# A change to a kernel

A Trainium2 kernel in Tile. Each change is traced through the code before it is run; then its result is given, and at the end why.

## The inputs

From the reference program:

~~~python
D_MODEL = 1024
BATCH = 1
SEQ = 256
DEPTH = 1
D_MIX = D_MODEL
D_A = D_MIX // 2
D_B = D_MIX - D_A
HEAD_CH = 64
N_HEADS_A = D_A // HEAD_CH
N_HEADS_B = D_B // HEAD_CH
CONV_A_WIDTH = 3
CONV_B_WIDTH = 31
D_IN = 3 * D_A + 2 * D_B
N_GROUPS = 4
EXPERTS_PER_GROUP = 8
N_EXPERTS = N_GROUPS * EXPERTS_PER_GROUP
TOP_K_IN_GROUP = 2
D_EXPERT = D_MODEL // 2
EPS = 1e-6
kernel_name = "hybrid_shortconv_conformer_hmoe_encoder"
_drawn_inputs = setup_inputs
def setup_inputs(seed: int = 0) -> dict:
    key = jax.random.key(seed)
    ks = jax.random.split(key, 20)
    f32 = jnp.float32
    nrm = lambda k, shape, scale: jax.random.normal(k, shape, f32) * scale
    L = DEPTH
    return {
        "x": jax.random.normal(ks[0], (BATCH, SEQ, D_MODEL), f32),
        "norm_mix_g": 1.0 + nrm(ks[1], (L, D_MODEL), 0.02),
        "w_in": nrm(ks[2], (L, D_MODEL, D_IN), D_MODEL ** -0.5),
        "conv_a_w": nrm(ks[3], (L, CONV_A_WIDTH, D_A), CONV_A_WIDTH ** -0.5),
        "conv_b_w": nrm(ks[4], (L, CONV_B_WIDTH, D_B), CONV_B_WIDTH ** -0.5),
        "conv_b_bias": nrm(ks[5], (L, D_B), 0.02),
        "ln_b_g": 1.0 + nrm(ks[6], (L, D_B), 0.02),
        "ln_b_b": nrm(ks[7], (L, D_B), 0.02),
        "beta_a": 1.0 + nrm(ks[8], (L, D_A), 0.02),
        "beta_b": 1.0 + nrm(ks[9], (L, D_B), 0.02),
        "w_out": nrm(ks[10], (L, D_MIX, D_MODEL), D_MIX ** -0.5),
        "norm_ffn_g": 1.0 + nrm(ks[11], (L, D_MODEL), 0.02),
        "w_route_group": nrm(ks[12], (L, D_MODEL, N_GROUPS), D_MODEL ** -0.5),
        "b_route_group": nrm(ks[13], (L, N_GROUPS), 0.01),
        "w_route_expert": nrm(ks[14], (L, D_MODEL, N_EXPERTS), D_MODEL ** -0.5),
        "b_route_expert": nrm(ks[15], (L, N_EXPERTS), 0.01),
        "w1": nrm(ks[16], (L, N_EXPERTS, D_MODEL, D_EXPERT), D_MODEL ** -0.5),
        "w3": nrm(ks[17], (L, N_EXPERTS, D_MODEL, D_EXPERT), D_MODEL ** -0.5),
        "w2": nrm(ks[18], (L, N_EXPERTS, D_EXPERT, D_MODEL), D_EXPERT ** -0.5),
        "norm_final_g": 1.0 + nrm(ks[19], (D_MODEL,), 0.02),
    }
def setup_inputs(seed=0):
    import zlib
    import numpy as np
    out = dict(_drawn_inputs(seed))
    spreads = {}
    factors = {'ln_b_g': 3.265,
     'ln_b_b': 3.61,
     'beta_a': 3.465,
     'beta_b': 3.23,
     'norm_ffn_g': 2.863,
     'b_route_group': 8.0,
     'b_route_expert': 4.232,
     'norm_final_g': 2.838}
    for name, (base, spread) in spreads.items():
        noise = np.random.default_rng([zlib.crc32(name.encode()), seed]).standard_normal(out[name].shape)
        drawn = base * np.exp(spread * noise) if base else spread * noise
        out[name] = __import__('jax').numpy.asarray(drawn.astype(out[name].dtype))
    for name, factor in factors.items():
        out[name] = (out[name] * factor).astype(out[name].dtype)
    return out
~~~

## The kernel

This version passes the check below. Parts that the changes do not touch are left out, as marked.

~~~python
from contextlib import ExitStack
import concourse.bass as bass
import concourse.tile as tile
from concourse import mybir
from concourse.bass import ds
from concourse.masks import make_identity
from concourse._compat import with_exitstack
FT = mybir.dt.float32
FR = mybir.dt.float32r
BF = mybir.dt.bfloat16
I32 = mybir.dt.int32
U32 = mybir.dt.uint32
AF = mybir.ActivationFunctionType
OP = mybir.AluOpType
AX = mybir.AxisListType
PSUM = bass.MemoryType.PSUM
P = 128
T = 256
D = 1024
KD = D // P
CM = 512
NB = CM // P
E_ALL = 32
GRP = 4
EPG = E_ALL // GRP
F = 512
KF = F // P
CAP = 64
EPS = 1e-6
NEG = -1e30
BIG = 1024.0
RING = 22
WA, WB = 3, 31
HALO = (WB - 1) // 2
@with_exitstack
def encoder_kernel(ctx, tc, x, norm_mix_g, w_in, conv_a_w, conv_b_w, conv_b_bias, ln_b_g, ln_b_b,
# ... lines 37 to 39 left out
    PE, V, S, G = nc.tensor, nc.vector, nc.scalar, nc.gpsimd
    ring = ctx.enter_context(tc.tile_pool(name="ring", bufs=1))
    cst = ctx.enter_context(tc.tile_pool(name="cst", bufs=1))
    pacc = ctx.enter_context(tc.tile_pool(name="pacc", bufs=1, space=PSUM))
    ps = ctx.enter_context(tc.tile_pool(name="ps", bufs=2, space=PSUM))
    mixctx = ExitStack()
    mx = mixctx.enter_context(tc.tile_pool(name="mx", bufs=1))
    ctx.enter_context(tc.manual_schedule())
    stream = []
    w_in_v = w_in[0].rearrange("(p k) c -> p k c", k=KD)
    COL = {"i": 0, "b": 1, "c": 2, "v": 3, "g": 4}
# ... lines 51 to 54 left out
    for name in "cib":
        c0 = COL[name] * CM
        for h in range(2):
            stream.append((("in", name, h), w_in_v[:, 4 * h:4 * h + 4, c0:c0 + CM]))
    w_out_v = w_out[0].rearrange("(b p) d -> p b d", p=P)
    for j in range(4):
        stream.append((("out", j), w_out_v[:, 2 * j:2 * j + 2, :]))
    w1_v = w1[0].rearrange("e (p k) f -> e p k f", k=KD)
    w3_v = w3[0].rearrange("e (p k) f -> e p k f", k=KD)
    w2_v = w2[0].rearrange("e (p k) d -> e p k d", k=KF)
    NP = E_ALL // 2
    W = {"w1": (w1_v, 4), "w3": (w3_v, 4), "w2": (w2_v, 2)}
    seq = [(pr, nm) for pr in range(NP - 2) for nm in ("w1", "w3", "w2")]
    seq += [(pr, nm) for pr in (NP - 2, NP - 1) for nm in ("w1", "w3")] + [(NP - 2, "w2")]
    for pr, nm in seq:
        wv, n = W[nm]
        for h in range(2):
            for e in (2 * pr, 2 * pr + 1):
                stream.append(((nm, e, h), wv[e][:, n * h:n * (h + 1), :]))
    for c, c0, n in ((0, 0, 512), (1, 512, 256), (2, 768, 256)):
        for e in (E_ALL - 2, E_ALL - 1):
            stream.append((("w2", e, c), w2_v[e][:, :, c0:c0 + n]))
    tiles, owner = {}, {}
    free = [(0, n) for n in range(RING)]
    order, halves = [1000], {}
    nxt = [0]
    def slot(key, dt=FT, name="wt"):
        free.sort()
        owner[key] = free.pop(0)[1]
        return ring.tile([P, 2048], dt, name=name, tag=f"w{owner[key]}")
    def done(*keys, rank=None):
        for key in keys:
            order[0] += 1
            free.append((rank or order[0], owner.pop(key)))
    def both(*keys):
        return [(w, key) for key in keys for w in ("hi", "lo")]
    def fill(upto=None, spare=0):
        while nxt[0] < (len(stream) if upto is None else upto):
            key, src = stream[nxt[0]]
            if key[2:] == (2,):
                tv = halves[key[1]][:, 1]
            elif len(free) <= spare:
                break
            elif src.shape[2] == 256 and key[0] == "w2":
                halves[key[1]] = slot(key).rearrange("p (h a b) -> p h a b", h=2, a=KF)
                tv = halves[key[1]][:, 0]
            else:
                tv = slot(key).rearrange("p (a b) -> p a b", a=src.shape[1])
            nc.sync.dma_start(out=tv, in_=src)
            tiles[key] = tv
            nxt[0] += 1
    NPR = WB + WA + 5
    R_B, R_A, R_BIAS, R_LG, R_LB, R_BA, R_BB = 0, WB, WB + WA, WB + WA + 1, WB + WA + 2, WB + WA + 3, WB + WA + 4
    vb = mx.tile([P, NB, T], FT, name="vb")
# ... lines 109 to 115 left out
    g1 = cst.tile([P, KD], FT, name="g1")
    S.dma_start(out=g1, in_=norm_mix_g.rearrange("o (p k) -> (o p) k", k=KD))
    S.dma_start(out=prow[0:WB], in_=conv_b_w[0])
    S.dma_start(out=prow[R_A:R_A + WA], in_=conv_a_w[0])
    S.dma_start(out=prow[R_BA:R_BA + 1], in_=beta_a)
    S.dma_start(out=prow[R_BB:R_BB + 1], in_=beta_b)
    x1 = cst.tile([P, 2, D], FT, name="x1")
# ... lines 123 to 129 left out
    epst = cst.tile([P, 1], FT, name="epst")
    V.memset(epst, EPS)
    warm = cst.tile([P, 1], FT, name="warm")
    S.activation(warm, epst, AF.Sqrt)
    ident = cst.tile([P, P], FT, name="ident")
    make_identity(nc, ident)
    NR = 8 + E_ALL
    g2 = cst.tile([P, KD], FT, name="g2")
    g2r = mx.tile([KD, P], FT, name="g2r")
    wr = cst.tile([P, KD, NR], FT, name="wr")
    brow = cst.tile([1, NR], FT, name="brow")
    V.memset(wr[:, :, GRP:8], 0.0)
    V.memset(brow[:, GRP:8], NEG)
    fill(10)
    nc.sync.dma_start(out=g2, in_=norm_ffn_g.rearrange("o (p k) -> (o p) k", k=KD))
    gf8 = cst.tile([KD, P], FT, name="gf8")
# ... lines 146 to 148 left out
    nc.sync.dma_start(out=wr[:, :, 8:NR], in_=w_route_expert[0].rearrange("(k p) r -> p k r", k=KD))
    nc.sync.dma_start(out=brow[:, 0:GRP], in_=b_route_group)
    nc.sync.dma_start(out=brow[:, 8:NR], in_=b_route_expert)
    fill(14)
    onesd = cst.tile([P, P], FT, name="onesd")
    V.memset(onesd, 1.0 / CM)
    hsel = cst.tile([P, 2], FT, name="hsel")
    V.memset(hsel, 0.0)
    for a in range(2):
        V.memset(hsel[64 * a:64 * a + 64, a:a + 1], 1.0 / 64.0)
    onerow = cst.tile([1, P], FT, name="onerow")
    V.memset(onerow, 1.0)
    ones_bf = cst.tile([P, P], BF, name="ones_bf")
    V.memset(ones_bf, 1.0)
    tri = cst.tile([P, P], BF, name="tri")
# ... lines 164 to 166 left out
    iota = cst.tile([P, CAP], FT, name="iota")
    G.iota(iota, pattern=[[1, CAP]], base=0, channel_multiplier=0, allow_small_or_imprecise_dtypes=True)
    ioe = cst.tile([P, E_ALL], FT, name="ioe")
    G.iota(ioe, pattern=[[1, E_ALL]], base=0, channel_multiplier=0, allow_small_or_imprecise_dtypes=True)
    gid = cst.tile([P, GRP, EPG], FT, name="gid")
    G.iota(gid, pattern=[[1, GRP], [0, EPG]], base=0, channel_multiplier=0,
           allow_small_or_imprecise_dtypes=True)
    def acc_tiles():
        return [[pacc.tile([P, 512], FT, name=f"acc{a}{b}", tag=f"acc{a}{b}") for b in range(2)]
                for a in range(2)]
    ntmp = [0]
    def tmp():
        ntmp[0] += 1
        return s2[:, ntmp[0] % 8]
    hT = mx.tile([P, KD, T], FT, name="hT")
    ca, y, xT = hT[:, 0:NB], hT[:, NB:], hT
    ss = cst.tile([P, 2], FT, name="ss")
    r1 = cst.tile([P, 2], FT, name="r1")
    pt = [t for row in acc_tiles() for t in row]
    prb = ps.tile([P, T], FT, name="prb", tag="mm")
    for _ in range(14):
# ... lines 188 to 194 left out
    S.activation(r1, ss, AF.Sqrt, bias=epst, scale=1.0 / D)
    V.reciprocal(r1, r1)
    for h in range(2):
        PE.transpose(prb[:, h * P:(h + 1) * P], r1[:, h:h + 1].to_broadcast([P, P]), ident)
    S.copy(rb, prb)
    for k in range(KD):
        V.scalar_tensor_tensor(hT[:, k], pt[k // 2][:, (k % 2) * T:(k % 2) * T + T], g1[:, k:k + 1], rb,
                               op0=OP.mult, op1=OP.mult)
    G.memset(ub[:, :, 0:HALO], 0.0)
    G.memset(ub[:, :, T + HALO:], 0.0)
    for ua in uab:
        G.memset(ua[:, 0:1], 0.0)
        G.memset(ua[:, T + 1:], 0.0)
    xhi = slot("xhi", FR, "xhi").rearrange("p (k t) -> p k t", k=KD)
    xlo = slot("xlo", FR, "xlo").rearrange("p (k t) -> p k t", k=KD)
    hi, lo = {}, {}
    def split_hi(key):
        w = tiles[key]
        h_ = slot(("hi", key), FR, "whi").rearrange("p (a b) -> p a b", a=w.shape[1])
        S.copy(h_, w)
        hi[key] = h_
    def split_lo(key, rank, eng=G):
        w = tiles.pop(key)
        l_ = slot(("lo", key), FR, "wlo").rearrange("p (a b) -> p a b", a=w.shape[1])
        eng.tensor_tensor(l_, w, hi[key].bitcast(FT), op=OP.subtract)
        lo[key] = l_
        done(key, rank=rank)
    NPJ = [0]
    def proj(name, b, between=None):
        NPJ[0] += 1
        p = ps.tile([P, T], FT, name="pj", tag=("h", "mm")[NPJ[0] % 2])
        if name in "gv":
            n = [("in", name, b // 2)] * KD
            sl = [(k, slice(b % 2 * P, (b % 2 + 1) * P)) for k in range(KD)]
        else:
            n = [("in", name, k // 4) for k in range(KD)]
            sl = [(k % 4, slice(b * P, (b + 1) * P)) for k in range(KD)]
        if n[0] not in hi:
            for k in range(KD):
                PE.matmul(p, tiles[n[k]][:, sl[k][0], sl[k][1]], hT[:, k], start=(k == 0), stop=(k == KD - 1))
            return p
        for k in range(KD):
            w = hi[n[k]][:, sl[k][0], sl[k][1]]
            PE.matmul(p, w, xhi[:, k], start=(k == 0), stop=False)
            PE.matmul(p, w, xlo[:, k], start=False, stop=False)
        if between:
            between()
        for k in range(KD):
            PE.matmul(p, lo[n[k]][:, sl[k][0], sl[k][1]], xhi[:, k], start=False, stop=(k == KD - 1))
        return p
    cacc = [pacc.tile([P, 512], FT, name=f"ca{b}", tag=f"acc0{b}") for b in range(2)]
    ready = [False] * NB
    prm = cst.tile([P, NB, NPR], FT, name="prm")
    def conv_one(b):
        a = cacc[b % 2][:, (b // 2) * T:(b // 2) * T + T]
        w = lambda j: prm[:, b, R_B + j:R_B + j + 1]
        V.tensor_scalar(a, ub[:, b, 0:T], w(0), prm[:, b, R_BIAS:R_BIAS + 1], op0=OP.mult, op1=OP.add)
        yield
        for j in range(1, WB):
            V.scalar_tensor_tensor(vb[:, b] if j == WB - 1 else a, ub[:, b, j:j + T], w(j), a,
                                   op0=OP.mult, op1=OP.add)
            yield
# ... lines 257 to 270 left out
    def run_taps(n):
        for _ in range(n):
            if next(taps, False) is False:
                return
    def sig(p):
        sg = tmp()
        S.activation(sg, p, AF.Sigmoid)
        return sg
    def val(b, sg):
        p = proj("v", b)
        V.tensor_tensor(ub[:, b, HALO:HALO + T], p, sg, op=OP.mult)
        ready[b] = True
    G_, V_, C_, I_, B_ = [[("in", n, h) for h in range(2)] for n in "gvcib"]
    pgt = proj("g", 0)
    S.copy(xhi, hT)
    V.tensor_tensor(xlo, hT, xhi.bitcast(FT), op=OP.subtract)
    sg = sig(pgt)
    pp = ps.tile([P, NB, NPR], FT, name="pp", tag="mm")
    for b in range(NB):
        PE.transpose(pp[:, b, :], prow[:, b * P:(b + 1) * P], ident[:NPR, :NPR])
    V.tensor_copy(prm, pp)
    val(0, sg)
    split_hi(G_[1])
    split_lo(G_[1], 23)
    run_taps(13)
    pgt = proj("g", 1)
    split_hi(V_[1])
    sg = sig(pgt)
    split_lo(V_[1], 28)
    val(1, sg)
    done(G_[0], V_[0], rank=24)
    split_hi(C_[0])
    split_lo(C_[0], 32)
    run_taps(13)
    sg = sig(proj("g", 2))
    val(2, sg)
    split_hi(C_[1])
    split_lo(C_[1], 37)
    split_hi(I_[0])
    run_taps(13)
    sg = sig(proj("g", 3))
    val(3, sg)
    S.activation(warm, epst, AF.Sqrt)
    done(*both(G_[1], V_[1]), rank=35)
    split_lo(I_[0], 41)
# ... lines 316 to 319 left out
    fill(spare=3)
    uas = {}
    def a_in(b):
        ai = tmp()
        S.copy(ai, proj("i", b))
        ua = uab[b % 2]
        G.tensor_tensor(ua[:, 1:T + 1], ai, ca[:, b], op=OP.mult)
        uas[b] = ua
    def a_conv(b):
        ua = uas.pop(b)
        for j in range(WA):
            t = y[:, b] if j == 0 else tmp()
            S.mul(t, ua[:, j:j + T], prm[:, b, R_A + j:R_A + j + 1])
            if j:
                G.tensor_tensor(y[:, b], y[:, b], t, op=OP.add)
    def a_out(b, between=None):
        V.tensor_tensor(y[:, b], proj("b", b, between), y[:, b], op=OP.mult)
    hst, sqh = {}, {}
    def head_stat(g0, b, first):
        if first:
            if b == 0:
                hst[g0] = ps.tile([P, NB, 2, 2], FT, name="hs", tag="mm")
            sqh[b] = tmp()
            S.activation(sqh[b], y[:, g0 + b], AF.Square)
            return
        for n in (b, b + 1):
            for h in range(2):
                PE.matmul(hst[g0][:, n, h], sqh[n][:, h * P:(h + 1) * P], hsel, start=True, stop=True)
    def head_factor(g0, b0, n, copy):
        rs = mx.tile([P, NB, 2, 2], FT, name="rs", bufs=2)
        S.activation(rs[:, 0:n], hst[g0][:, b0:b0 + n], AF.Sqrt, bias=epst)
        V.reciprocal(rs[:, 0:n], rs[:, 0:n])
        out_ = []
        for b in range(n):
            rx = tmp().rearrange("p (h a c) -> p h a c", h=2, a=2)
            copy[b](rx, rs[:, b, :, :, None].to_broadcast([P, 2, 2, 64]))
            out_.append(rx)
        return out_
    def head_bcast(*rxs):
        p = ps.tile([P, 2, T], FT, name="hb", tag="h")
        for i, rx in enumerate(rxs):
            for h in range(2):
                PE.transpose(p[:, i, h * P:(h + 1) * P], rx[:, h].rearrange("p a b -> p (a b)"), ident)
        return [p[:, i] for i in range(len(rxs))]
    for b in range(NB):
        S.copy(ca[:, b], proj("c", b))
        if b == 0:
            split_hi(B_[1])
            split_lo(B_[1], 55)
    done(*both(*C_), rank=45)
    fill(spare=2)
    a_in(0)
    split_hi(("out", 2))
# ... lines 373 to 380 left out
    fill(spare=2)
    run_taps(94 - 39)
    ascale = {}
    def a_head(b, n):
        for i, r in enumerate(head_factor(0, b, n, [S.copy] * n)):
            ascale[b + i] = r
    def a_scale(b0):
        for b, p in zip((b0, b0 + 1), head_bcast(ascale[b0], ascale[b0 + 1])):
            t = tmp()
            S.mul(t, p, prm[:, b, R_BA:R_BA + 1])
            G.tensor_tensor(y[:, b], y[:, b], t, op=OP.mult)
    acc1 = [pacc.tile([P, 512], FT, name=f"acc1{b}", tag=f"acc1{b}") for b in range(2)]
    accs = [None, acc1]
    def oproj_a(blk, h, nh):
        w = tiles["out", blk // 2][:, blk % 2, nh * 512:(nh + 1) * 512]
        PE.matmul(accs[h][nh], y[:, blk, h * P:(h + 1) * P], w, start=(blk == 0), stop=False)
# ... lines 397 to 422 left out
    run_taps(200)
    done("s1")
    mu = ps.tile([P, T], FT, name="mu", tag="mm")
    for b in range(NB):
        PE.matmul(mu, onesd, vb[:, b], start=(b == 0), stop=(b == NB - 1))
    fill()
    accs[0] = [pacc.tile([P, 512], FT, name=f"acc0{b}", tag=f"acc0{b}") for b in range(2)]
    rest = [(2, 1, 0), (2, 1, 1), (3, 1, 0), (3, 1, 1)] + [(blk, 0, nh) for blk in range(NB) for nh in range(2)]
    def more(n):
        for _ in range(n):
            if rest:
                oproj_a(*rest.pop(0))
    va = [ps.tile([P, 1], FT, name="va", tag=("mm", "h")[h]) for h in range(2)]
    sqs = ca
    more(1)
    for b in range(NB):
        V.tensor_tensor(vb[:, b], vb[:, b], mu, op=OP.subtract)
        S.activation(sqs[:, b], vb[:, b], AF.Square)
        for h in range(2):
            PE.matmul(va[h], sqs[:, b, h * P:(h + 1) * P], onesd[:, 0:1], start=(b == 0), stop=(b == NB - 1))
    more(1)
    rv = mx.tile([P, 2], FT, name="rv")
    for h in range(2):
        S.activation(rv[:, h:h + 1], va[h], AF.Sqrt, bias=epst)
    S.activation(warm, epst, AF.Silu)
    V.reciprocal(rv, rv)
    prv = ps.tile([P, T], FT, name="prv", tag="mm")
    for h in range(2):
        PE.transpose(prv[:, h * P:(h + 1) * P], rv[:, h:h + 1].to_broadcast([P, P]), ident)
    more(2)
    hst[NB] = ps.tile([P, NB, 2, 2], FT, name="hs", tag="mm")
    for b in range(NB):
        V.tensor_tensor(vb[:, b], vb[:, b], prv, op=OP.mult)
        S.activation(vb[:, b], vb[:, b], AF.Silu, bias=prm[:, b, R_LB:R_LB + 1],
                     scale=prm[:, b, R_LG:R_LG + 1])
    S.activation(warm, epst, AF.Sqrt)
    for b in range(NB):
        sq = tmp()
# ... lines 461 to 475 left out
    fill()
    def oproj(blk, h, c0, n):
        o = accs[h][c0 // 512][:, c0 % 512:c0 % 512 + n]
        ts_ = slice(h * P, (h + 1) * P)
        cs = slice(c0, c0 + n)
        wh = hi["out", 2 + blk // 2][:, blk % 2, cs]
        wl = lo["out", 2 + blk // 2][:, blk % 2, cs]
        PE.matmul(o, yhi[:, blk, ts_], wh, start=False, stop=False)
        PE.matmul(o, yhi[:, blk, ts_], wl, start=False, stop=False)
        PE.matmul(o, ylo[:, blk, ts_], wh, start=False, stop=(blk == NB - 1 and (c0 + n) % 512 == 0))
    lg = cst.tile([P, 2, NR], FT, name="lg")
    gm = cst.tile([P, 2, 8], FT, name="gm")
    gi = cst.tile([P, 2, 8], U32, name="gi")
    gf = cst.tile([P, 2], FT, name="gf")
    le = cst.tile([P, 2, E_ALL], FT, name="le")
    gidf = gid.rearrange("p a b -> p (a b)")
    em = cst.tile([P, 2, 8], FT, name="em")
    ei = cst.tile([P, 2, 8], U32, name="ei")
    ef = cst.tile([P, 2, 2], FT, name="ef")
    m1 = cst.tile([P, 2, E_ALL], FT, name="m1")
    m2 = cst.tile([P, 2, E_ALL], FT, name="m2")
    mb = cst.tile([P, 2, E_ALL], BF, name="mb")
    pm = cst.tile([P, 2, E_ALL], FT, name="pm")
    def route(h):
        V.max(gm[:, h], lg[:, h, 0:8])
        V.max_index(gi[:, h], gm[:, h], lg[:, h, 0:8])
        V.tensor_copy(gf[:, h:h + 1], gi[:, h, 0:1])
        V.tensor_scalar(le[:, h], gidf, gf[:, h:h + 1], NEG, op0=OP.not_equal, op1=OP.mult)
        V.tensor_tensor(le[:, h], le[:, h], lg[:, h, 8:NR], op=OP.add)
        V.max(em[:, h], le[:, h])
        V.max_index(ei[:, h], em[:, h], le[:, h])
        V.tensor_copy(ef[:, h], ei[:, h, 0:2])
        V.tensor_scalar(m1[:, h], ioe, ef[:, h, 0:1], None, op0=OP.is_equal)
        V.scalar_tensor_tensor(mb[:, h], ioe, ef[:, h, 1:2], m1[:, h], op0=OP.is_equal, op1=OP.add)
        V.tensor_scalar(pm[:, h], mb[:, h], -BIG, BIG, op0=OP.mult, op1=OP.add)
    pg = ps.tile([P, KD], FT, name="pg", tag="mm")
    PE.transpose(pg, g2r, ident[:KD, :KD])
    V.tensor_tensor(wr, wr, pg[:, :, None].to_broadcast([P, KD, NR]), op=OP.mult)
    bb = cst.tile([P, NR], FT, name="bb")
    pbb = ps.tile([P, NR], FT, name="pbb", tag="mm")
    PE.matmul(pbb, onerow, brow, start=True, stop=True)
    S.copy(bb, pbb)
    r2 = cst.tile([P, 2], FT, name="r2")
    s4 = cst.tile([P, 2, 4], FT, name="s4")
    def residual(h, q):
        sl = slice(q * 256, (q + 1) * 256)
        V.tensor_tensor(x1[:, h, sl], accs[h][q // 2][:, q % 2 * 256:q % 2 * 256 + 256], x1[:, h, sl], op=OP.add)
        S.activation(vb[:, q], x1[:, h, sl], AF.Square, accum_out=s4[:, h, q:q + 1])
    def turn_x(h, q, copy):
        p = ps.tile([P, 2, P], FT, name="xtp", tag="h")
        for k in range(2):
            PE.transpose(p[:, k], x1[:, h, (2 * q + k) * P:(2 * q + k + 1) * P], ident)
        copy(xT[:, 2 * q:2 * q + 2, h * P:(h + 1) * P], p)
    def logits(h, q):
        hs = slice(h * P, (h + 1) * P)
        if q == 0:
            pls[h] = ps.tile([P, NR], FT, name="pl", tag="mm")
        for k in range(2 * q, 2 * q + 2):
            PE.matmul(pls[h], xT[:, k, hs], wr[:, k], start=(k == 0), stop=(k == KD - 1))
    def scale2(h):
        V.tensor_reduce(out=ss[:, h:h + 1], in_=s4[:, h], axis=AX.X, op=OP.add)
        S.activation(r2[:, h:h + 1], ss[:, h:h + 1], AF.Sqrt, bias=epst, scale=1.0 / D)
        V.reciprocal(r2[:, h:h + 1], r2[:, h:h + 1])
    def finish(h):
        V.scalar_tensor_tensor(lg[:, h], pls[h], r2[:, h:h + 1], bb, op0=OP.mult, op1=OP.add)
    pls = {}
    def onehot_half(g, pr, h, sc):
        for e in range(2):
            n = 2 * pr + e
            V.tensor_scalar(g[:, h, e * CAP:(e + 1) * CAP], iota, pm[:, h, n:n + 1], sc(h, n),
                            op0=OP.is_equal, op1=OP.mult)
    def oproj_b(h, c0, n, between=None):
        for blk in range(NB):
            oproj(blk, h, c0, n)
            if between and blk == 1:
                between()
        for q in range(c0 // 256, (c0 + n) // 256):
            residual(h, q)
    pos = ps.tile([P, 2, E_ALL], FT, name="pos", tag="mm")
    def slot_of(h):
        if h:
            PE.matmul(pos[:, 1], ones_bf, mb[:, 0], start=True, stop=False)
            PE.matmul(pos[:, 1], tri, mb[:, 1], start=False, stop=True)
        else:
            PE.matmul(pos[:, 0], tri, mb[:, 0], start=True, stop=True)
        V.tensor_tensor(pm[:, h], pos[:, h], pm[:, h], op=OP.add)
    pos = ps.tile([P, 2, E_ALL], FT, name="pos", tag="mm")
    def slot_of(h):
        if h:
            PE.matmul(pos[:, 1], ones_bf, mb[:, 0], start=True, stop=False)
            PE.matmul(pos[:, 1], tri, mb[:, 1], start=False, stop=True)
        else:
            PE.matmul(pos[:, 0], tri, mb[:, 0], start=True, stop=True)
        V.tensor_tensor(pm[:, h], pos[:, h], pm[:, h], op=OP.add)
    oproj_b(0, 0, 512)
    oproj_b(0, 512, 512)
    turn_x(0, 0, S.copy)
    turn_x(0, 1, V.tensor_copy)
    scale2(0)
    oproj_b(1, 0, 512)
    turn_x(0, 2, S.copy)
    turn_x(0, 3, S.copy)
    logits(0, 0)
    logits(0, 1)
    def mid():
        logits(0, 2)
        logits(0, 3)
        finish(0)
        route(0)
        turn_x(1, 0, S.copy)
        turn_x(1, 1, S.copy)
    oproj_b(1, 512, 512, mid)
    turn_x(1, 2, S.copy)
    logits(1, 0)
    logits(1, 1)
    slot_of(0)
    turn_x(1, 3, V.tensor_copy)
    logits(1, 2)
    logits(1, 3)
    done(*both(("out", 2), ("out", 3)), "yhl")
    gt0 = slot("gt0")[:, 0:4 * CAP].rearrange("p (h s) -> p h s", h=2)
    fill()
    dummy = ps.tile([P, P], FT, name="dummy", tag="h")
    for _ in range(12):
        PE.transpose(dummy, ident, ident)
    onehot_half(gt0, 0, 0, lambda h, n: r2[:, h:h + 1])
    scale2(1)
    finish(1)
    route(1)
    slot_of(1)
    onehot_half(gt0, 0, 1, lambda h, n: r2[:, h:h + 1])
    mixctx.close()
    wk = ctx.enter_context(tc.tile_pool(name="wk", bufs=1))
    def onehot(pr, sc):
        g = wk.tile([P, 2, 2 * CAP], FT, name="gt", bufs=2)
        for h in range(2):
            onehot_half(g, pr, h, sc)
        return g
    def gather_half(xg, g, q):
        p = ps.tile([P, 4, P], FT, name="gp", tag="mm")
        for k in range(4):
            for h in range(2):
                xk = x1[:, h].rearrange("p (d k) -> p k d", k=KD)
                PE.matmul(p[:, k], xk[:, 4 * q + k], g[:, h], start=(h == 0), stop=(h == 1))
        V.tensor_tensor(xg[:, 4 * q:4 * q + 4], p,
                        g2[:, 4 * q:4 * q + 4, None].to_broadcast([P, 4, P]), op=OP.mult)
    def xg_tile():
        return wk.tile([P, KD, 2 * CAP], FT, name="xg")
    xgs = {0: xg_tile()}
# ... lines 625 to 627 left out
    w12 = cst.tile([P, 2, 2], FT, name="w12")
    pe_ = cst.tile([P, 2, GRP], FT, name="pe_")
    psel = cst.tile([P, 2], FT, name="psel")
    ngm = cst.tile([P, 2], FT, name="ngm")
    nem = cst.tile([P, 2], FT, name="nem")
# ... lines 633 to 637 left out
    wsum = cst.tile([P, 2], FT, name="wsum")
    V.tensor_tensor(wsum, w12[:, :, 0], w12[:, :, 1], op=OP.add)
    V.tensor_tensor(wsum, wsum, psel, op=OP.mult)
    V.reciprocal(wsum, wsum)
    cw = cst.tile([P, 2, E_ALL], FT, name="cw")
    V.tensor_tensor(w12, w12, wsum[:, :, None].to_broadcast([P, 2, 2]), op=OP.mult)
    V.tensor_tensor(m2, mb, m1, op=OP.subtract)
    V.tensor_tensor(m2, m2, w12[:, :, 1:2].to_broadcast([P, 2, E_ALL]), op=OP.mult)
    V.tensor_tensor(m1, m1, w12[:, :, 0:1].to_broadcast([P, 2, E_ALL]), op=OP.mult)
    V.tensor_tensor(cw, m1, m2, op=OP.add)
    cnt = ps.tile([P, E_ALL], FT, name="cnt", tag="mm")
    PE.matmul(cnt, ones_bf, mb[:, 0], start=True, stop=False)
    PE.matmul(cnt, ones_bf, mb[:, 1], start=False, stop=True)
    cmax = cst.tile([P, 1], FT, name="cmax")
    V.tensor_reduce(out=cmax, in_=cnt, axis=AX.X, op=OP.max)
    cint = cst.tile([P, 1], I32, name="cint")
    V.tensor_copy(cint, cmax)
    accm = acc_tiles()
    def spread(g, gw=None):
        p = ps.tile([P, 2, P], FT, name="gwp", tag="mm")
        for h in range(2):
            PE.transpose(p[:, h], g[:, h], ident)
        gw = wk.tile([P, 2, P], FT, name="gw") if gw is None else gw
        S.copy(gw, p)
        return gw
    def hidden(pr):
        xg = xgs.pop(pr)
        hs = []
        for nm in ("w1", "w3"):
            p = ps.tile([P, F], FT, name="ph", tag="h")
            for k in range(KD):
                for e in range(2):
                    w = tiles[nm, 2 * pr + e, k // 4]
                    PE.matmul(p[e * CAP:(e + 1) * CAP], xg[:, k, e * CAP:(e + 1) * CAP], w[:, k % 4],
                              start=(k == 0), stop=(k == KD - 1))
                if k % 4 == 3:
                    done(*[(nm, 2 * pr + e, k // 4) for e in range(2)])
                    fill()
            hs.append(p)
            if nm == "w1":
                sl = wk.tile([P, F], FT, name="sl", bufs=1)
                S.activation(sl, p, AF.Silu)
        V.tensor_tensor(sl, hs[1], sl, op=OP.mult)
        return sl
    def turn(a, at=None):
        p = ps.tile([P, KF, P], FT, name="tp", tag="mm")
        ak = a.rearrange("p (f k) -> p k f", k=KF)
        for k in range(KF):
            PE.transpose(p[:, k], ak[:, k], ident)
        at = wk.tile([P, KF, P], FT, name="at") if at is None else at
        V.tensor_copy(at, p)
        return at
    def down(pr, at):
        pn = [ps.tile([P, 512], FT, name="yp", tag="mm") for _ in range(2)]
        for kh in range(2):
            for nh in range(2):
                for k in (2 * kh, 2 * kh + 1):
                    for e in range(2):
                        w = tiles["w2", 2 * pr + e, kh]
                        PE.matmul(pn[nh][e * CAP:(e + 1) * CAP], at[:, k, e * CAP:(e + 1) * CAP],
                                  w[:, k % 2, nh * 512:(nh + 1) * 512], start=(k == 0), stop=(k == KF - 1))
            done(*[("w2", 2 * pr + e, kh) for e in range(2)])
            fill()
        ys = []
        for nh in range(2):
            ysb = wk.tile([P, 512], FT, name="ysb", bufs=2)
            S.copy(ysb, pn[nh])
            ys.append(ysb)
        return ys
    def combine(pr, gw, ys):
        for h in range(2):
            for nh in range(2):
                PE.matmul(accm[h][nh], gw[:, h], ys[nh], start=(pr == 0), stop=(pr == NP - 2))
    def general():
        top = nc.values_load(cint[0:1, 0:1], min_val=0, max_val=T)
        with tc.If(top > CAP):
            gen = slot("gen")
            cr, cr2 = [gen[:, i * 2 * E_ALL:(i + 1) * 2 * E_ALL].rearrange("p (h e) -> p h e", h=2) for i in range(2)]
            dg2 = gen[:, 1024:1024 + 2 * P].rearrange("p (h t) -> p h t", h=2)
            V.tensor_scalar(cr, pm, float(CAP), None, op0=OP.is_ge)
            V.tensor_tensor(cr, cr, cw, op=OP.mult)
            tT = slot("tT").rearrange("p (k t) -> p k t", k=KD)
            for h in range(2):
                V.tensor_scalar(dg2[:, h], ident, r2[:, h:h + 1], None, op0=OP.mult)
                xk = x1[:, h].rearrange("p (d k) -> p k d", k=KD)
                for k in range(KD):
                    p = ps.tile([P, P], FT, name="ftp", tag="mm")
                    PE.matmul(p, xk[:, k], dg2[:, h], start=True, stop=True)
                    V.tensor_scalar(tT[:, k, h * P:(h + 1) * P], p, g2[:, k:k + 1], None, op0=OP.mult)
            with tc.For_i(0, E_ALL) as e:
                def fetch(wv, k, n):
                    ts = []
                    for h in range(2):
                        tv = slot((k, n, len(owner))).rearrange("p (a b) -> p a b", b=n)
                        nc.sync.dma_start(out=tv, in_=wv[ds(e, 1)][0][:, h * (k // 2):(h + 1) * (k // 2), :])
                        ts.append(tv)
                    return ts
                f1 = fetch(w1_v, KD, F)
                f3 = fetch(w3_v, KD, F)
                f2 = fetch(w2_v, KF, D)
                for h in range(2):
                    hs = []
                    for f in (f1, f3):
                        p = ps.tile([P, F], FT, name="fh", tag="h")
                        for k in range(KD):
                            PE.matmul(p, tT[:, k, h * P:(h + 1) * P], f[k // 4][:, k % 4],
                                      start=(k == 0), stop=(k == KD - 1))
                        hs.append(p)
                    sl = wk.tile([P, F], FT, name="sl", bufs=1)
                    S.activation(sl, hs[0], AF.Silu)
                    a = sl
                    V.scalar_tensor_tensor(a, hs[1], cr[:, h, 0:1], sl, op0=OP.mult, op1=OP.mult)
                    at = turn(a, gen[:, 1536:].rearrange("p (k t) -> p k t", k=KF))
                    for nh in range(2):
                        p = ps.tile([P, 512], FT, name="fy", tag="mm")
                        for k in range(KF):
                            PE.matmul(p, at[:, k], f2[k // 2][:, k % 2, nh * 512:(nh + 1) * 512],
                                      start=(k == 0), stop=(k == KF - 1))
                        sl_ = slice(nh * 512, (nh + 1) * 512)
                        V.tensor_tensor(x1[:, h, sl_], p, x1[:, h, sl_], op=OP.add)
                V.tensor_copy(cr2[:, :, 0:E_ALL - 1], cr[:, :, 1:E_ALL])
                V.tensor_copy(cr[:, :, 0:E_ALL - 1], cr2[:, :, 0:E_ALL - 1])
    prev = None
    for pr in range(NP):
        last = pr == NP - 1
        gn = None if last else onehot(pr + 1, lambda h, n: r2[:, h:h + 1])
        gs = onehot(pr, lambda h, n: cw[:, h, n:n + 1])
        if not last:
            xgs[pr + 1] = xg_tile()
        a = hidden(pr)
        if last:
            break
        if prev is not None:
            combine(*prev)
        else:
            gather_half(xgs[1], gn, 0)
        gw = spread(gs)
        at = turn(a)
        for q in range(0 if prev is not None else 1, 2):
            gather_half(xgs[pr + 1], gn, q)
        if pr < NP - 2:
            prev = (pr, gw, down(pr, at))
    xl = slot("xl")
    gwl = spread(gs, xl[:, 0:2 * P].rearrange("p (h t) -> p h t", h=2))
    atl = turn(a, xl[:, 1024:1024 + KF * P].rearrange("p (k t) -> p k t", k=KF))
    S.activation(warm, epst, AF.Sqrt)
    gfb = slot("gfb")[:, 0:D]
    for nh in range(2):
        p = ps.tile([P, 512], FT, name="gfp", tag="mm")
        for k in range(4):
            PE.matmul(p[:, k * P:(k + 1) * P], ident[0:KD, 4 * nh + k:4 * nh + k + 1].to_broadcast([KD, P]),
                      gf8, start=True, stop=True)
        S.copy(gfb[:, nh * 512:(nh + 1) * 512], p)
    general()
    combine(NP - 2, gw, down(NP - 2, at))
    for h in range(2):
        for nh in range(2):
            sl = slice(nh * 512, (nh + 1) * 512)
            V.tensor_tensor(x1[:, h, sl], accm[h][nh], x1[:, h, sl], op=OP.add)
    s6 = cst.tile([P, 2, 3], FT, name="s6")
    xo = slot("xo").rearrange("p (h d) -> p h d", h=2)
    for c, (c0, n) in enumerate(((0, 512), (512, 256), (768, 256))):
        sl = slice(c0, c0 + n)
        p = ps.tile([P, n], FT, name="yp", tag="mm")
        for k in range(KF):
            for e in range(2):
                PE.matmul(p[e * CAP:(e + 1) * CAP], atl[:, k, e * CAP:(e + 1) * CAP],
                          tiles["w2", 2 * NP - 2 + e, c][:, k], start=(k == 0), stop=(k == KF - 1))
        ysb = wk.tile([P, 512], FT, name="ysb", bufs=2)[:, 0:n]
        S.copy(ysb, p)
        for h in range(2):
            p = pacc.tile([P, n], FT, name="last", tag=f"acc{h}{c % 2}")
            PE.matmul(p, gwl[:, h], ysb, start=True, stop=True)
            V.tensor_tensor(x1[:, h, sl], p, x1[:, h, sl], op=OP.add)
            S.activation(xo[:, 0, sl], x1[:, h, sl], AF.Square, accum_out=s6[:, h, c:c + 1])
            if h:
                V.tensor_tensor(xo[:, h, sl], x1[:, h, sl], gfb[:, sl], op=OP.mult)
    V.tensor_reduce(out=ss, in_=s6, axis=AX.X, op=OP.add)
    S.activation(r2, ss, AF.Sqrt, bias=epst, scale=1.0 / D)
    V.reciprocal(r2, r2)
    ov = out[0].rearrange("(h p) d -> p h d", p=P)
    for nh in range(2):
        sl = slice(nh * 512, (nh + 1) * 512)
        V.scalar_tensor_tensor(x1[:, 0, sl], x1[:, 0, sl], r2[:, 0:1], gfb[:, sl], op0=OP.mult, op1=OP.mult)
        nc.sync.dma_start(out=ov[:, 0, sl], in_=x1[:, 0, sl])
        S.mul(x1[:, 1, sl], xo[:, 1, sl], r2[:, 1:2])
        nc.sync.dma_start(out=ov[:, 1, sl], in_=x1[:, 1, sl])
_INS = ["x", "norm_mix_g", "w_in", "conv_a_w", "conv_b_w", "conv_b_bias", "ln_b_g", "ln_b_b",
        "beta_a", "beta_b", "w_out", "norm_ffn_g", "w_route_group", "b_route_group",
        "w_route_expert", "b_route_expert", "w1", "w3", "w2", "norm_final_g"]
_OUTS = [((1, 256, 1024), "float32")]
def kernel(**inputs):
# ... lines 830 to 835 left out
    for name in _INS:
        a = _np.ascontiguousarray(inputs[name])
        arrays[f"in_{name}_dram"] = a
        args.append(nc.dram_tensor(f"in_{name}_dram", a.shape, mybir.dt.from_np(a.dtype), kind="ExternalInput").ap())
    for i, (shape, dtype) in enumerate(_OUTS):
        dt = mybir.dt.from_np(_np.dtype(dtype))
        args.append(nc.dram_tensor(f"out_{i}_dram", shape, dt, kind="ExternalOutput").ap())
# ... lines 843 to 848 left out
~~~

## The check

Each version is built for the chip and then run in the instruction-level simulator with its race detector on. The run must end, and the outputs must be finite and agree with the reference within bounds. A version can fail by a data race, a semaphore race, a deadlock, NaN or inf, wrong values, a read of memory that it has not written, or a refusal by the build. The simulator fills memory that was never written with NaN and refuses most reads of bytes that still belong to an earlier tile. Tile gives a tile its slot at its first write; tiles of one tag take their slots in the order in which the code first writes them, while other ready work may be reordered; a deadlock over slots is found when the kernel is built.

## Change 1, to the kernel above

~~~diff
--- before.py
+++ after.py
@@ -64,16 +64,17 @@
     w2_v = w2[0].rearrange("e (p k) d -> e p k d", k=KF)
     NP = E_ALL // 2
     W = {"w1": (w1_v, 4), "w3": (w3_v, 4), "w2": (w2_v, 2)}
-    seq = [(pr, nm) for pr in range(NP - 2) for nm in ("w1", "w3", "w2")]
-    seq += [(pr, nm) for pr in (NP - 2, NP - 1) for nm in ("w1", "w3")] + [(NP - 2, "w2")]
+    seq = [(pr, nm) for pr in range(NP - 1) for nm in ("w1", "w3", "w2")]
+    seq += [(NP - 1, "w1"), (NP - 2, "w2"), (NP - 1, "w3")]
+    seq.remove((NP - 2, "w2"))
     for pr, nm in seq:
         wv, n = W[nm]
         for h in range(2):
             for e in (2 * pr, 2 * pr + 1):
                 stream.append(((nm, e, h), wv[e][:, n * h:n * (h + 1), :]))
-    for c, c0, n in ((0, 0, 512), (1, 512, 256), (2, 768, 256)):
+    for c in range(4):
         for e in (E_ALL - 2, E_ALL - 1):
-            stream.append((("w2", e, c), w2_v[e][:, :, c0:c0 + n]))
+            stream.append((("w2", e, c), w2_v[e][:, :, c * 256:(c + 1) * 256]))
     tiles, owner = {}, {}
     free = [(0, n) for n in range(RING)]
     order, halves = [1000], {}
@@ -91,7 +92,7 @@
     def fill(upto=None, spare=0):
         while nxt[0] < (len(stream) if upto is None else upto):
             key, src = stream[nxt[0]]
-            if key[2:] == (2,):
+            if key[0] == "w2" and src.shape[2] == 256 and key[2] % 2:
                 tv = halves[key[1]][:, 1]
             elif len(free) <= spare:
                 break
@@ -149,7 +150,7 @@
     nc.sync.dma_start(out=wr[:, :, 8:NR], in_=w_route_expert[0].rearrange("(k p) r -> p k r", k=KD))
     nc.sync.dma_start(out=brow[:, 0:GRP], in_=b_route_group)
     nc.sync.dma_start(out=brow[:, 8:NR], in_=b_route_expert)
-    fill(14)
+    fill(12)
     onesd = cst.tile([P, P], FT, name="onesd")
     V.memset(onesd, 1.0 / CM)
     hsel = cst.tile([P, 2], FT, name="hsel")
@@ -208,6 +209,16 @@
     xhi = slot("xhi", FR, "xhi").rearrange("p (k t) -> p k t", k=KD)
     xlo = slot("xlo", FR, "xlo").rearrange("p (k t) -> p k t", k=KD)
     hi, lo = {}, {}
+    gvh = slot("gvh", FR, "gvh").rearrange("p (n k c) -> p n k c", n=2, k=KD)
+    gvl = slot("gvl", FR, "gvl").rearrange("p (n k c) -> p n k c", n=2, k=KD)
+    def split_first(n, what):
+        w = tiles["in", "gv"[n], 0][:, :, P:2 * P]
+        if what == "hi":
+            S.copy(gvh[:, n], w)
+            hi["gv"[n]] = gvh[:, n]
+        else:
+            V.tensor_tensor(gvl[:, n], w, gvh[:, n].bitcast(FT), op=OP.subtract)
+            lo["gv"[n]] = gvl[:, n]
     def split_hi(key):
         w = tiles[key]
         h_ = slot(("hi", key), FR, "whi").rearrange("p (a b) -> p a b", a=w.shape[1])
@@ -223,15 +234,19 @@
     def proj(name, b, between=None):
         NPJ[0] += 1
         p = ps.tile([P, T], FT, name="pj", tag=("h", "mm")[NPJ[0] % 2])
-        if name in "gv":
+        if name in "gv" and b < 2:
+            n = [name] * KD
+            sl = [(k, slice(0, P)) for k in range(KD)]
+        elif name in "gv":
             n = [("in", name, b // 2)] * KD
             sl = [(k, slice(b % 2 * P, (b % 2 + 1) * P)) for k in range(KD)]
         else:
             n = [("in", name, k // 4) for k in range(KD)]
             sl = [(k % 4, slice(b * P, (b + 1) * P)) for k in range(KD)]
-        if n[0] not in hi:
+        if b == 0 and name in "gv":
+            w = tiles["in", name, 0]
             for k in range(KD):
-                PE.matmul(p, tiles[n[k]][:, sl[k][0], sl[k][1]], hT[:, k], start=(k == 0), stop=(k == KD - 1))
+                PE.matmul(p, w[:, k, 0:P], hT[:, k], start=(k == 0), stop=(k == KD - 1))
             return p
         for k in range(KD):
             w = hi[n[k]][:, sl[k][0], sl[k][1]]
@@ -282,8 +297,13 @@
         ready[b] = True
     G_, V_, C_, I_, B_ = [[("in", n, h) for h in range(2)] for n in "gvcib"]
     pgt = proj("g", 0)
-    S.copy(xhi, hT)
-    V.tensor_tensor(xlo, hT, xhi.bitcast(FT), op=OP.subtract)
+    split_first(0, "hi")
+    for k in (0, 4):
+        S.copy(xhi[:, k:k + 4], hT[:, k:k + 4])
+        V.tensor_tensor(xlo[:, k:k + 4], hT[:, k:k + 4], xhi[:, k:k + 4].bitcast(FT), op=OP.subtract)
+    split_first(0, "lo")
+    split_first(1, "hi")
+    split_first(1, "lo")
     sg = sig(pgt)
     pp = ps.tile([P, NB, NPR], FT, name="pp", tag="mm")
     for b in range(NB):
@@ -298,7 +318,9 @@
     sg = sig(pgt)
     split_lo(V_[1], 28)
     val(1, sg)
-    done(G_[0], V_[0], rank=24)
+    done(G_[0], V_[0], rank=17)
+    done("gvh", "gvl", rank=22)
+    fill(14)
     split_hi(C_[0])
     split_lo(C_[0], 32)
     run_taps(13)
@@ -361,8 +383,11 @@
             for h in range(2):
                 PE.transpose(p[:, i, h * P:(h + 1) * P], rx[:, h].rearrange("p a b -> p (a b)"), ident)
         return [p[:, i] for i in range(len(rxs))]
-    for b in range(NB):
-        S.copy(ca[:, b], proj("c", b))
+    for b in (0, 2):
+        pc = []
+        pc.append(proj("c", b, lambda: pc.append(None)))
+        S.copy(ca[:, b], pc[-1])
+        S.copy(ca[:, b + 1], proj("c", b + 1))
         if b == 0:
             split_hi(B_[1])
             split_lo(B_[1], 55)
@@ -432,18 +457,20 @@
         for _ in range(n):
             if rest:
                 oproj_a(*rest.pop(0))
-    va = [ps.tile([P, 1], FT, name="va", tag=("mm", "h")[h]) for h in range(2)]
     sqs = ca
     more(1)
     for b in range(NB):
         V.tensor_tensor(vb[:, b], vb[:, b], mu, op=OP.subtract)
         S.activation(sqs[:, b], vb[:, b], AF.Square)
-        for h in range(2):
-            PE.matmul(va[h], sqs[:, b, h * P:(h + 1) * P], onesd[:, 0:1], start=(b == 0), stop=(b == NB - 1))
+    for b in range(1, NB):
+        V.tensor_tensor(sqs[:, 0], sqs[:, 0], sqs[:, b], op=OP.add)
+    more(2)
+    va = ps.tile([P, 2], FT, name="va", tag="mm")
+    for h in range(2):
+        PE.matmul(va[:, h:h + 1], sqs[:, 0, h * P:(h + 1) * P], onesd[:, 0:1], start=True, stop=True)
     more(1)
     rv = mx.tile([P, 2], FT, name="rv")
-    for h in range(2):
-        S.activation(rv[:, h:h + 1], va[h], AF.Sqrt, bias=epst)
+    S.activation(rv, va, AF.Sqrt, bias=epst)
     S.activation(warm, epst, AF.Silu)
     V.reciprocal(rv, rv)
     prv = ps.tile([P, T], FT, name="prv", tag="mm")
@@ -496,7 +523,7 @@
     m2 = cst.tile([P, 2, E_ALL], FT, name="m2")
     mb = cst.tile([P, 2, E_ALL], BF, name="mb")
     pm = cst.tile([P, 2, E_ALL], FT, name="pm")
-    def route(h):
+    def route_a(h):
         V.max(gm[:, h], lg[:, h, 0:8])
         V.max_index(gi[:, h], gm[:, h], lg[:, h, 0:8])
         V.tensor_copy(gf[:, h:h + 1], gi[:, h, 0:1])
@@ -504,6 +531,7 @@
         V.tensor_tensor(le[:, h], le[:, h], lg[:, h, 8:NR], op=OP.add)
         V.max(em[:, h], le[:, h])
         V.max_index(ei[:, h], em[:, h], le[:, h])
+    def route_b(h):
         V.tensor_copy(ef[:, h], ei[:, h, 0:2])
         V.tensor_scalar(m1[:, h], ioe, ef[:, h, 0:1], None, op0=OP.is_equal)
         V.scalar_tensor_tensor(mb[:, h], ioe, ef[:, h, 1:2], m1[:, h], op0=OP.is_equal, op1=OP.add)
@@ -517,10 +545,15 @@
     S.copy(bb, pbb)
     r2 = cst.tile([P, 2], FT, name="r2")
     s4 = cst.tile([P, 2, 4], FT, name="s4")
-    def residual(h, q):
+    def residual(h, q, dve=False):
         sl = slice(q * 256, (q + 1) * 256)
         V.tensor_tensor(x1[:, h, sl], accs[h][q // 2][:, q % 2 * 256:q % 2 * 256 + 256], x1[:, h, sl], op=OP.add)
-        S.activation(vb[:, q], x1[:, h, sl], AF.Square, accum_out=s4[:, h, q:q + 1])
+        if not dve:
+            S.activation(vb[:, q], x1[:, h, sl], AF.Square, accum_out=s4[:, h, q:q + 1])
+    def square(h, q):
+        sl = slice(q * 256, (q + 1) * 256)
+        V.scalar_tensor_tensor(vb[:, q], x1[:, h, sl], 1.0, x1[:, h, sl], op0=OP.mult, op1=OP.mult,
+                               accum_out=s4[:, h, q:q + 1])
     def turn_x(h, q, copy):
         p = ps.tile([P, 2, P], FT, name="xtp", tag="h")
         for k in range(2):
@@ -549,6 +582,7 @@
             oproj(blk, h, c0, n)
             if between and blk == 1:
                 between()
+    def add_b(h, c0, n):
         for q in range(c0 // 256, (c0 + n) // 256):
             residual(h, q)
     pos = ps.tile([P, 2, E_ALL], FT, name="pos", tag="mm")
@@ -568,11 +602,14 @@
             PE.matmul(pos[:, 0], tri, mb[:, 0], start=True, stop=True)
         V.tensor_tensor(pm[:, h], pos[:, h], pm[:, h], op=OP.add)
     oproj_b(0, 0, 512)
+    add_b(0, 0, 512)
     oproj_b(0, 512, 512)
+    add_b(0, 512, 512)
     turn_x(0, 0, S.copy)
     turn_x(0, 1, V.tensor_copy)
     scale2(0)
     oproj_b(1, 0, 512)
+    add_b(1, 0, 512)
     turn_x(0, 2, S.copy)
     turn_x(0, 3, S.copy)
     logits(0, 0)
@@ -581,27 +618,31 @@
         logits(0, 2)
         logits(0, 3)
         finish(0)
-        route(0)
+        route_a(0)
         turn_x(1, 0, S.copy)
         turn_x(1, 1, S.copy)
     oproj_b(1, 512, 512, mid)
+    residual(1, 2, True)
+    residual(1, 3, True)
     turn_x(1, 2, S.copy)
-    logits(1, 0)
-    logits(1, 1)
+    square(1, 2)
+    turn_x(1, 3, V.tensor_copy)
+    S.activation(vb[:, 3], x1[:, 1, 768:], AF.Square, accum_out=s4[:, 1, 3:4])
+    scale2(1)
+    for q in range(4):
+        logits(1, q)
+    route_b(0)
+    finish(1)
+    route_a(1)
     slot_of(0)
-    turn_x(1, 3, V.tensor_copy)
-    logits(1, 2)
-    logits(1, 3)
     done(*both(("out", 2), ("out", 3)), "yhl")
     gt0 = slot("gt0")[:, 0:4 * CAP].rearrange("p (h s) -> p h s", h=2)
     fill()
     dummy = ps.tile([P, P], FT, name="dummy", tag="h")
-    for _ in range(12):
+    for _ in range(16):
         PE.transpose(dummy, ident, ident)
+    route_b(1)
     onehot_half(gt0, 0, 0, lambda h, n: r2[:, h:h + 1])
-    scale2(1)
-    finish(1)
-    route(1)
     slot_of(1)
     onehot_half(gt0, 0, 1, lambda h, n: r2[:, h:h + 1])
     mixctx.close()
@@ -660,10 +701,11 @@
         gw = wk.tile([P, 2, P], FT, name="gw") if gw is None else gw
         S.copy(gw, p)
         return gw
-    def hidden(pr):
-        xg = xgs.pop(pr)
-        hs = []
-        for nm in ("w1", "w3"):
+    acts = {}
+    def hidden(pr, nms=("w1", "w3")):
+        xg = xgs[pr]
+        sl = None
+        for nm in nms:
             p = ps.tile([P, F], FT, name="ph", tag="h")
             for k in range(KD):
                 for e in range(2):
@@ -673,12 +715,12 @@
                 if k % 4 == 3:
                     done(*[(nm, 2 * pr + e, k // 4) for e in range(2)])
                     fill()
-            hs.append(p)
             if nm == "w1":
-                sl = wk.tile([P, F], FT, name="sl", bufs=1)
-                S.activation(sl, p, AF.Silu)
-        V.tensor_tensor(sl, hs[1], sl, op=OP.mult)
-        return sl
+                acts[pr] = wk.tile([P, F], FT, name="sl", bufs=1)
+                S.activation(acts[pr], p, AF.Silu)
+        if "w3" in nms:
+            V.tensor_tensor(acts[pr], p, acts[pr], op=OP.mult)
+        return acts[pr]
     def turn(a, at=None):
         p = ps.tile([P, KF, P], FT, name="tp", tag="mm")
         ak = a.rearrange("p (f k) -> p k f", k=KF)
@@ -743,7 +785,7 @@
                             PE.matmul(p, tT[:, k, h * P:(h + 1) * P], f[k // 4][:, k % 4],
                                       start=(k == 0), stop=(k == KD - 1))
                         hs.append(p)
-                    sl = wk.tile([P, F], FT, name="sl", bufs=1)
+                    sl = gen[:, 256:256 + F]
                     S.activation(sl, hs[0], AF.Silu)
                     a = sl
                     V.scalar_tensor_tensor(a, hs[1], cr[:, h, 0:1], sl, op0=OP.mult, op1=OP.mult)
@@ -764,9 +806,9 @@
         gs = onehot(pr, lambda h, n: cw[:, h, n:n + 1])
         if not last:
             xgs[pr + 1] = xg_tile()
-        a = hidden(pr)
         if last:
             break
+        a = hidden(pr)
         if prev is not None:
             combine(*prev)
         else:
@@ -777,9 +819,8 @@
             gather_half(xgs[pr + 1], gn, q)
         if pr < NP - 2:
             prev = (pr, gw, down(pr, at))
-    xl = slot("xl")
-    gwl = spread(gs, xl[:, 0:2 * P].rearrange("p (h t) -> p h t", h=2))
-    atl = turn(a, xl[:, 1024:1024 + KF * P].rearrange("p (k t) -> p k t", k=KF))
+    hidden(NP - 1, ("w1",))
+    general()
     S.activation(warm, epst, AF.Sqrt)
     gfb = slot("gfb")[:, 0:D]
     for nh in range(2):
@@ -788,30 +829,42 @@
             PE.matmul(p[:, k * P:(k + 1) * P], ident[0:KD, 4 * nh + k:4 * nh + k + 1].to_broadcast([KD, P]),
                       gf8, start=True, stop=True)
         S.copy(gfb[:, nh * 512:(nh + 1) * 512], p)
-    general()
-    combine(NP - 2, gw, down(NP - 2, at))
+    ys = down(NP - 2, at)
+    a = hidden(NP - 1, ("w3",))
+    xl = slot("xl")
+    gwl = spread(gs, xl[:, 0:2 * P].rearrange("p (h t) -> p h t", h=2))
+    combine(NP - 2, gw, ys)
+    atl = turn(a, xl[:, 1024:1024 + KF * P].rearrange("p (k t) -> p k t", k=KF))
     for h in range(2):
         for nh in range(2):
             sl = slice(nh * 512, (nh + 1) * 512)
             V.tensor_tensor(x1[:, h, sl], accm[h][nh], x1[:, h, sl], op=OP.add)
-    s6 = cst.tile([P, 2, 3], FT, name="s6")
+    s6 = cst.tile([P, 2, 4], FT, name="s6")
     xo = slot("xo").rearrange("p (h d) -> p h d", h=2)
-    for c, (c0, n) in enumerate(((0, 512), (512, 256), (768, 256))):
-        sl = slice(c0, c0 + n)
-        p = ps.tile([P, n], FT, name="yp", tag="mm")
+    def down_col(c):
+        p = ps.tile([P, 256], FT, name="yp", tag="mm")
         for k in range(KF):
             for e in range(2):
                 PE.matmul(p[e * CAP:(e + 1) * CAP], atl[:, k, e * CAP:(e + 1) * CAP],
                           tiles["w2", 2 * NP - 2 + e, c][:, k], start=(k == 0), stop=(k == KF - 1))
-        ysb = wk.tile([P, 512], FT, name="ysb", bufs=2)[:, 0:n]
+        ysb = wk.tile([P, 512], FT, name="ysb", bufs=2)[:, 0:256]
         S.copy(ysb, p)
+        return ysb
+    def combine_col(c, ysb):
+        sl = slice(c * 256, (c + 1) * 256)
         for h in range(2):
-            p = pacc.tile([P, n], FT, name="last", tag=f"acc{h}{c % 2}")
+            p = pacc.tile([P, 256], FT, name="last", tag=f"acc{h}{c % 2}")
             PE.matmul(p, gwl[:, h], ysb, start=True, stop=True)
             V.tensor_tensor(x1[:, h, sl], p, x1[:, h, sl], op=OP.add)
             S.activation(xo[:, 0, sl], x1[:, h, sl], AF.Square, accum_out=s6[:, h, c:c + 1])
             if h:
                 V.tensor_tensor(xo[:, h, sl], x1[:, h, sl], gfb[:, sl], op=OP.mult)
+    for c in range(4):
+        ysb = down_col(c)
+        if c:
+            combine_col(c - 1, yprev)
+        yprev = ysb
+    combine_col(3, yprev)
     V.tensor_reduce(out=ss, in_=s6, axis=AX.X, op=OP.add)
     S.activation(r2, ss, AF.Sqrt, bias=epst, scale=1.0 / D)
     V.reciprocal(r2, r2)
~~~

### Trace

1. Hunks in order.
   - `seq`: last pairs are reordered. The final `w2` pair is cut into four 256-wide columns, and the test for the second half in `fill` changes.
   - `fill(14)` becomes `fill(12)`, with `fill(14)` later.
   - New ring tiles `gvh`, `gvl`; `split_first`; a `proj` branch for g/v with `b < 2`; `xhi`/`xlo` built in halves; new ranks on `done`.
   - The c loop goes in pairs with a `between` lambda.
   - `va`: one `[P, 2]` PSUM tile (tag mm) after summing squares in `sqs[:, 0]`.
   - `route` is split into `route_a` and `route_b`; `residual(dve)`, `square`, `add_b`; the half-1 tail is reordered; 16 dummies.
   - `hidden(pr, nms)` with `acts`; `general` takes `sl` from `gen[:, 256:768]`; last pair split around `general()`; `down_col`/`combine_col`, `s6` of 4 columns.

2. Stream order. `range(NP - 1)` gives pairs 0..14. After the removal the tail is (14,w1), (14,w3), (15,w1), (14,w2), (15,w3), then columns. Consumption is `hidden(14)`, `hidden(NP - 1, ("w1",))`, `down(NP - 2, at)`, `hidden(NP - 1, ("w3",))`, `down_col`. The two orders agree, so no tile is asked for behind one not yet streamed.

3. Halves. The order is c=0 for experts 30 and 31, then c=1, 2, 3. c=0 takes a slot through `elif src.shape[2] == 256`; c=1 has `key[2] % 2` and lands in `halves[key[1]][:, 1]`; c=2 replaces `halves[key[1]]` with a new slot, c=3 fills it. Each half is 4·256 = 1024 elements, two make 2048. Ordinary w2 keys with h=1 have width 1024, so `src.shape[2] == 256` keeps them off this branch. `tiles["w2", 2 * NP - 2 + e, c][:, k]` is `[P, 256]`, matching `p`.

4. Early ring count. Let base be slots taken in left-out lines (`s1` is certainly one; `s2` may be). Formerly the peak was base+14+2, +2 for G1, -1, +2 for V1 = base+19. Now it is base+12+2+2 = base+16, then 18, 17, 19: the same peak. After `done(G_[0], V_[0], rank=17)` and `done("gvh", "gvl", rank=22)` it is base+14, and `fill(14)` brings base+16, the old value at that point. Can out(2) and out(3) wait on something later? With base 2 all 22 slots have been used, so the sort gives them the rank-17 slots of G0 and V0, whose readers (`proj(.., 0)` and `split_first`) all stand earlier. No cycle.

5. `proj("g", 1)`. `n = [name] * KD`, and `hi["g"]` is `gvh[:, 0]`, shape `[P, 8, 128]`; `w = hi["g"][:, k, 0:128]`. The source `tiles["in", "g", 0][:, :, P:2 * P]` holds exactly the columns that `b % 2 == 1` used. Both `gvh` and `gvl` parts are written before `proj("g", 1)` and `val(1, sg)`. The product is hi·xhi + hi·xlo + lo·xhi, the form used for the other blocks. `b == 0` reads the raw tile with `hT`. Does some c, i or b block depend on the removed raw path? C is split in print, `done(*both(G_[1], V_[1]))` and the I/B[1] splits point the same way; the I[1] and B[0] splits are in left-out lines and remain unseen.

6. c loop. The lambda runs inside `proj`, so `pc` is `[None, p]`, and `pc[-1]` is `p`. Blocks 0,1,2,3 each get copied. `NPJ` still advances once per block, so tags h and mm still alternate. The B[1] split now follows block 1 and nothing reads it before.

7. Variance. Summing four squares then one matmul by `onesd[:, 0:1]` equals the accumulated form. The two groups on `va[:, 0:1]` and `va[:, 1:2]` share a bank. Does the second start hurt the first? The Trainium skill's PSUM page says a first matmul clears bits, not data, and each group is a single matmul that nothing accumulates onto later, so column 0 survives. `rv` `[P, 2]` from `va` `[P, 2]` matches. On tag mm the order is mu, va, prv, hs with two buffers; mu's last reader precedes prv. `more` is called for 1, 2, 1, 2: entries (2,1,0) to (3,1,1) then two of half 0; between these calls no line writes `y`, and `accs[0]` is set above. Closed.

8. Half 1 of the router. s4 columns for h=1: 0 and 1 by `residual` in `add_b(1, 0, 512)`, 2 by `square(1, 2)`, 3 by the explicit activation. All precede `scale2(1)`. `square` multiplies x1·1.0·x1 on VectorE from SBUF with `accum_out`. Is that operand legal and is it a sum? The Trainium skill describes VectorE accumulator outputs and names `tensor_scalar`; it does not say whether this instruction has one or which operation reduces. This stays a residual risk rather than a fault.

9. Routing order. `route_a(0)` writes `ei[:, 0]` in `mid`; `route_b(0)` reads it, writes `mb[:, 0]`, `pm[:, 0]`; then `slot_of(0)`. `finish(1)` reads `pls[1]`, complete after four `logits(1, q)`, and `r2[:, 1:2]` from `scale2(1)`. `route_b(1)` precedes `slot_of(1)` and its `onehot_half`. Tag mm: pls0, pls1, then `pos` at its first write takes pls0's slot after `finish(0)`. `turn_x(1, 3)` comes before `logits(1, 3)`. No stale read.

10. Last pairs. `hidden(15, ("w1",))` puts `acts[15]` in the one-buffer `sl`; `acts[14]` was last read by `turn(a)` in trip 14. `acts[15]` then lives through `general()`. Would `general` want that tag? It now uses `gen[:, 256:768]`; cr is 0:64, cr2 64:128, dg2 1024:1280, at 1536:2048: disjoint. No live PSUM tile of tag h or mm crosses it, since the silu has read `ph`; `accm` is in other tags. `xgs[15]` was filled in trip 14, before `general` changes x1, and it is not popped until never, so the second call finds it.

11. Ring at `general()`. Resident: w2 of pair 14, 4 slots; w3 of pair 15, 4; last columns, 4: 12 of 22, so the stream is wholly issued. Left 10, less whatever stays owned (`gt0` perhaps; its release may be in lines 625-627). Need gen, tT and six fetches = 8, then `gfb` = 9. One permanent owner still fits. Two would empty `free` at `slot("gfb")`; formerly 12 were left for 8, so the margin is thinner. Releases of `s2`, `xhi`, `xlo` are in left-out lines, if they are slots. After that `down` frees 4 and w3 frees 4, for `xl` and `xo`.

12. Tail. `ys` holds both ysb buffers until `combine(NP - 2, gw, ys)`; only then `down_col(0)` writes one. Trips: c=0 makes y0; c=1 makes y1, then combine 0; c=2 reuses y0's buffer after its readers; the last is `combine_col(3, yprev)`. `last` tags alternate by c%2; each is read by the x1 addition before reuse. s6 gets eight written entries, reduced over X to `[P, 2]`. The accumulation closes at `stop=(pr == NP - 2)` before x1 reads `accm`.

13. Weighing. No printed line yields a failure. The riskiest access is `acts[15]` held across `general()`, closed by `sl = gen[:, 256:256 + F]`. The unseen remainders are the I[1] and B[0] splits, the slot margin at `gfb` (at most one permanent owner) and `accum_out` on `scalar_tensor_tensor`. The forecast is a pass.

Verdict before the run: it passes the check (chance of passing: 77 in 100).

### Result

The version passed the check.

## Why change 1 passed

A near version deadlocked:

~~~text
DeadlockException: Deadlock detected!
Tile sl_3391 (needed by I-3294, BassTileConditionalBlock from kernel.py::755) is waiting for a slot of tag 'sl' (without tag= or offset=, a tile's tag is its name) of pool 'wk' (bufs=1); all of that tag's slots are held by sl_3278.
If the tiles on a line above must be live at the same time, raise bufs= for their tag or give some of them another tag.
  line 896, in kernel: with _tile.TileContext(nc) as tc:
~~~

From that version to this one:

~~~diff
--- before.py
+++ after.py
@@ -786,5 +786,5 @@
                                       start=(k == 0), stop=(k == KD - 1))
                         hs.append(p)
-                    sl = wk.tile([P, F], FT, name="sl", bufs=1)
+                    sl = gen[:, 256:256 + F]
                     S.activation(sl, hs[0], AF.Silu)
                     a = sl
~~~

The easiest place to break is the activation tile that now lives across `general()`. `hidden(NP - 1, ("w1",))` writes `acts[15]` into `wk.tile([P, F], FT, name="sl", bufs=1)`, and its remaining readers, `V.tensor_tensor(acts[pr], p, acts[pr], op=OP.mult)` in `hidden(NP - 1, ("w3",))` and then the transposes of `atl = turn(a, ...)`, come only after `general()`. What keeps it right is `sl = gen[:, 256:256 + F]`: columns 256 to 768 of a ring tile, clear of `cr`/`cr2` (0:128), `dg2` (1024:1280) and `at` (1536:2048).

The near version differs only there, with `sl = wk.tile([P, F], FT, name="sl", bufs=1)`. Its message says the conditional block needs `sl_3391` while the only slot is held by `sl_3278`; by the code that is `acts[15]`, the only `sl` tile written before the block and read after it. The block cannot start without the slot; the slot is not free until `turn` has read the w3 product, and the code places both after the block. The build found the cycle, so no program existed.

In the passing kernel before the change that same line was harmless: `hidden` and `turn` for the last pair stood before `general()`, so `sl` had no later reader. The rule, one slot for one tag with `bufs=1`, comes from the code and the message.

On a chip. No chip run of this version is shown, and a pass in the simulator leaves that open.

The trace in hindsight. The forecast was right. Step 10 decided it: `acts[15]` "then lives through `general()`", with the disjoint ranges of `gen` added up. The counts recompute: peak base+19 before and after, 12 resident slots at `general()`, 10 left for 9, `s6` with eight entries. The pass settles the doubt of step 8 for the checker: `accum_out` on `scalar_tensor_tensor` is accepted and gives values within bounds. It settles step 11 as well: `free` was not empty at `slot("gfb")`. Steps 5 and 11 rested partly on left-out lines, for the I[1] and B[0] splits and for the release of `gt0`.

To carry over. When a tile's last read is moved past a conditional block, check whether the block first writes another tile of the same tag, and whether `bufs` gives both a slot.
